# A change to a kernel

A Trainium2 kernel in raw Bass. Each change is traced through the code before it is run; then its result is given, and at the end why.

## The inputs

From the reference program:

~~~python
D_MODEL = 2048
BATCH = 1
SEQ = 256
DEPTH = 1
CHUNK = 64
LEFT_CHUNKS = 8
BAND = LEFT_CHUNKS + 1
N_HEADS = 16
HEAD_DIM = 64
ATTN_WIDTH = N_HEADS * HEAD_DIM
MAX_REL = 128
POOL_WINDOWS = (2, 4, 8, 16)
N_POOL_GROUPS = len(POOL_WINDOWS)
POOL_WIDTH = D_MODEL // 2
POOL_GROUP = POOL_WIDTH // N_POOL_GROUPS
IN_WIDTH = 3 * ATTN_WIDTH + POOL_WIDTH + 2 * D_MODEL
D_FF = ((8 * D_MODEL + 3 * 256 - 1) // (3 * 256)) * 256
EPS = 1e-6
NEG_INF = -1e30
D_MIX = D_MODEL
NSA_HEADS = 8
NSA_KV_HEADS = 2
NSA_GROUP = NSA_HEADS // NSA_KV_HEADS
NSA_HEAD_DIM = 128
NSA_WIDTH = NSA_HEADS * NSA_HEAD_DIM
NSA_KV_WIDTH = NSA_KV_HEADS * NSA_HEAD_DIM
CMP_BLOCK = 32
CMP_STRIDE = 16
SLC_BLOCK = 64
SLC_TOP_N = 16
WINDOW = 512
SLC_QBLK = 64
WIN_QBLK = 128
RWKV_WIDTH = D_MIX - NSA_WIDTH
RWKV_HEAD_DIM = 64
RWKV_HEADS = RWKV_WIDTH // RWKV_HEAD_DIM
DECAY_LORA = 64
AAA_LORA = 64
SHIFT_COLS = 3 * RWKV_WIDTH + DECAY_LORA + AAA_LORA
NUM_BUCKETS = 32
MAX_DISTANCE = 1024
def setup_inputs(seed=0):
    out = dict(first_inputs(seed))
    for name, value in second_inputs(seed + 1).items():
        if name != "x":
            out[name + "_2"] = value
    return out
def setup_inputs(seed=0):
    import zlib
    import numpy as np
    out = dict(_drawn_inputs(seed))
    spreads = {}
    factors = {'norm_mix': 3.164,
     'rel_bias': 4.624,
     'pool_scale': 3.52,
     'cmp_pos_k_2': 27.11,
     'cmp_pos_v_2': 3.566,
     'rwkv_ln_b_2': 3.88,
     'norm_ffn': 8.0}
    for name, (base, spread) in spreads.items():
        noise = np.random.default_rng([zlib.crc32(name.encode()), seed]).standard_normal(out[name].shape)
        drawn = base * np.exp(spread * noise) if base else spread * noise
        out[name] = __import__('jax').numpy.asarray(drawn.astype(out[name].dtype))
    for name, factor in factors.items():
        out[name] = (out[name] * factor).astype(out[name].dtype)
    return out
~~~

## The kernel

This version passes the check below. Parts that the changes do not touch are left out, as marked.

~~~python
import math
from contextlib import ExitStack
import numpy as np
import concourse.bass as bass
from concourse import mybir
ALU = mybir.AluOpType
ACT = mybir.ActivationFunctionType
AX = mybir.AxisListType.X
F32 = mybir.dt.float32
F32R = mybir.dt.float32r
P = 128
S = 256
TT = S // P
# ... lines 14 to 77 left out
def program(nc, a, out):
    with ExitStack() as ctx:
        sems = {}
        def sem(name):
            if name not in sems:
                sems[name] = ctx.enter_context(nc.semaphore(name))
            return sems[name]
        BASE = 16640
        cursor = [BASE]
        def at(name, shape, dt=F32, offset=None):
            if offset is None:
                offset = cursor[0]
                size = 4 * int(np.prod(shape[1:]))
                cursor[0] += -(-size // 32) * 32
                assert cursor[0] <= 229368, (name, cursor[0])
            return nc.alloc_sbuf_tensor_at(name, shape, dt, offset=offset)
        class Region:
            def __init__(self, start, size):
                self.start, self.at, self.end = start, start, start + size
            def __call__(self, name, shape, dt=F32):
                size = -(-4 * int(np.prod(shape[1:])) // 32) * 32
                assert self.at + size <= self.end, (name, self.at + size - self.end)
                t = at(name, shape, dt, self.at)
                self.at += size
                return t
        resid = at("resid", [P, TT, D])
        XT0 = cursor[0]
        xT_hi = at("xT_hi", [P, KT, S], F32R)
        xT_lo = at("xT_lo", [P, KT, S], F32R)
        raw = at("raw", [P, RAW_SLOTS, BLK])
        w_hi = at("w_hi", [P, SPLIT_SLOTS, BLK], F32R)
        w_lo = at("w_lo", [P, SPLIT_SLOTS, BLK], F32R)
        Z0 = cursor[0]
        cursor[0] += 65536
# ... lines 112 to 122 stand in the diff
        F0 = cursor[0]
        FSZ = 229368 - F0
        qkvu = at("qkvu", [P, TT, 4096], F32, Z0)
        gate = at("gate", [P, TT, 2 * D], F32, Z0 + 32768)
        mT_hi = at("mT_hi", [P, KT, S], F32R, Z0)
        mT_lo = at("mT_lo", [P, KT, S], F32R, Z0 + 16384)
        actT = at("actT", [P, FKT, S], F32, Z0)
        z2 = at("z2", [P, TT, N2], F32, Z0)
        scaled = at("scaled", [P, TT, D], F32, OY0)
        oy = at("oy", [P, TT, D], F32, OY0)
        r = Region(OY0, 16384)
        relb = r("relb", [P, 2, 256])
        qst = r("qst", [P, TT, P])
        kst = r("kst", [P, TT, P])
        vst = r("vst", [P, TT, P])
        qkT = r("qkT", [P, 2, S])
        prob = r("prob", [P, 2, 384])
        probT = r("probT", [P, 2, 384])
        r = Region(OY0, 16384)
        g_act = r("g_act", [P, TT, CC])
        h_act = r("h_act", [P, TT, CC])
        m_tmp = r("m_tmp", [P, TT, CC])
        r = Region(F0, FSZ)
        smax = r("smax", [P, 4])
        ssum = r("ssum", [P, 4])
        rowp = r("rowp", [P, 2, S])
# ... lines 149 to 165 left out
        fin_gain = at("fin_gain", [P, D], F32, XT0)
# ... lines 167 to 179 left out
        pT2 = at("pT2", [P, 2, 384], F32, r.at)
# ... lines 181 to 187 left out
        q2 = r("q2", [P, TT, P])
        q2T = r("q2T", [P, S])
        pr = r("pr", [P, 2, 384])
        prc = r("prc", [P, TT, 16])
        mx2 = r("mx2", [P, 3, TT])
        sm2 = r("sm2", [P, 3, TT])
        pcT = r("pcT", [16, S])
        r = Region(XT0, 32768)
        bv = r("bv", [P, TT, 1024])
        masks = r("masks", [P, 11, P])
        l2 = r("l2", [P, 1024])
        l2s = r("l2s", [P, P])
        lora = r("lora", [P, S])
        ar = r("ar", [P, TT, 2, P])
        bT = r("bT", [P, TT, P])
        kTt = r("kTt", [P, TT, P])
        tokm = r("tokm", [P, TT, 4, P])
        snap = r("snap", [P, 4, P])
        AtT = r("AtT", [P, TT, P])
        Ml1 = r("Ml1", [P, 4, P])
        r = Region(Z0, 10240)
        Mm = r("Mm", [P, 4, 4, P])
        Ml0 = r("Ml0", [P, 4, P])
        r = Region(Z0 + 4 * N2, 10240)
        TX = r("TX", [P, 2, 4, P])
# ... lines 213 to 218 stand in the diff
        wa = r("wa", [P, 2, S])
        Pc = r("Pc", [P, 4, 65])
        iP = r("iP", [P, S])
        kkn = r("kkn", [P, S])
        tmpf = r("tmpf", [P, S])
        zero64 = r("zero64", [P, 64])
        W1 = r("W1", [P, TT, 2, 64])
        Uu = r("Uu", [P, TT, 2, 64])
        bon = r("bon", [P, TT, 2])
        st16 = r("st16", [P, 2, TT, 16])
        free = z2[:, :, C_R:C_R + 3072].rearrange("p t (x n) -> p t x n", x=3)
        shift_gated, gain_gated, ysq = free[:, :, 0, :], free[:, :, 1, :], free[:, :, 2, :]
        sig_a, sig_b = shift_gated, gain_gated
        lnw, lnb = free[:, 0, 2, :], free[:, 1, 2, :]
        y2 = at("y2", [P, TT, D], F32, Z0)
        post_gain = at("post_gain", [P, D], F32, Z0 + 16384)
        ysc = at("ysc", [P, TT, D], F32, XT0)
        ps = ctx.enter_context(nc.psum_tensor("ps", [P, 8, 512], F32))
        rel_dram = nc.dram_tensor("rel_row_dram", (16, 384), F32, kind="Internal").ap()
        rel_rows = nc.dram_tensor("rel_rows_dram", (P, 16, 384), F32, kind="Internal").ap()
        buck_rows = nc.dram_tensor("buck_rows_dram", (P, HN, 512), F32, kind="Internal").ap()
        buck_dram = nc.dram_tensor("buck_row_dram", (HN, 512), F32, kind="Internal").ap()
        landed = [sem(f"block_landed_{s}") for s in range(RAW_SLOTS)]
        hi_ready, block_split, block_used = sem("hi_ready"), sem("block_split"), sem("block_used")
        drained = [sem("acc_drained_0"), sem("acc_drained_1")]
        class Chain:
# ... lines 245 to 250 left out
            def loop(self, start, end, n):
                return ChainLoop(self, start, end, n)
# ... lines 253 to 310 left out
        def split_hi(act, b0, per, i, k):
# ... lines 312 to 314 left out
            nc.scalar.copy(w_hi[:, k % 2, :], raw[:, k % 4, :]).then_inc(hi_ready, 1)
# ... lines 316 to 321 left out
        def product_steps(eng, split, b0, per, i, ends, before={}):
# ... lines 323 to 329 left out
        def mm_block(pe, b0, per, i, k, hi, lo, kt0, bank, start, stop, width=CC):
# ... lines 331 to 397 left out
        def rms_dve(dve, link, n):
# ... lines 399 to 402 left out
            nc.vector.reciprocal(rinv[:, n % 2, :], stats[:, 2:4]).then_inc(sem("rinv_ready"), 1)
            dve.wait_ge(sem("rinv_ready"), n + 1)
        T0, T1, T2, T3 = 4, 5, 6, 7
        def shifted(rows, width):
            _, heads, pitch = rows.shape
            return bass.AP(tensor=rows.tensor, offset=P - 1, ap=[[heads * pitch - 1, P], [pitch, heads], [1, width]])
# ... lines 409 to 413 left out
        def rwkv_act(act, link):
# ... lines 415 to 418 left out
            nc.scalar.copy(fT[:, 0, 1:S + 1], ps[:, T0, 0:S]).then_inc(sem("lora_copied"), 1)
            act.wait_ge(sem("lora_mixed"), 1)
            nc.scalar.activation(lora[0:64, :], lora[0:64, :], ACT.Tanh).then_inc(sem("lora_ready"), 1)
            act.wait_ge(sem("rwkv_loaded"), 48)
            def stage(i):
                for x in range(3):
                    nc.scalar.copy(stg[:, :, x, :], z2[:, :, bass.ds(i * P + (C_R + 1024 * x), P)])\
                        .then_inc(sem("feat_staged"), 1)
                nc.scalar.copy(l2s[:], l2[:, bass.ds(i * P, P)]).then_inc(sem("l2_staged"), 1)
            def features(i):
                act.wait_ge(sem("feat_turned"), i + 1)
                nc.scalar.copy(fT[:, 0:2, 1:S + 1], ps[:, T0, :].rearrange("p (x n) -> p x n", x=2))\
                    .then_inc(sem("fT_ready"), 1)
                nc.scalar.copy(fT[:, 2, 1:S + 1], ps[:, T1, 0:S]).then_inc(sem("fT_ready"), 1)
            def exps(i):
                act.wait_ge(sem("lora_done"), i + 1)
                for x in range(2):
                    nc.scalar.activation(wa[:, x, :], ps[:, T2 + x, 0:S], ACT.Exp, scale=-1.0,
                                         bias=nw0a0[:, x, bass.ds(i, 1)]).then_inc(sem("wa_exp"), 1)
            def decay(i):
                act.wait_ge(sem("wa_sigmoid"), i + 1)
                nc.scalar.activation(wa[:, 0, :], wa[:, 0, :], ACT.Exp, scale=-HALF).then_inc(sem("decay_ready"), 1)
            def norm(i):
                act.wait_ge(sem("kk_summed"), i + 1)
                nc.scalar.activation(tmpf[:], ps[:, T0, 0:S], ACT.Sqrt).then_inc(sem("kk_norm"), 1)
            def pair(i, ahead):
# ... lines 445 to 450 stand in the diff
                    act.wait_ge(sem("x1_turned"), i * 2 + (h + 1))
                    nc.scalar.copy(Tm[:, 2 * h:2 * h + 2, :], ps[:, h, 0:S].rearrange("p (m n) -> p m n", m=2))\
                        .then_inc(sem("t1_ready"), 1)
                for lev in range(LEVELS):
                    for h in range(2):
                        act.wait_ge(sem("y_made"), i * (2 * LEVELS) + (2 * lev + h + 1))
                        nc.scalar.copy(Ym[:, 2 * h:2 * h + 2, :], ps[:, h, 0:S].rearrange("p (m n) -> p m n", m=2))\
                            .then_inc(sem("y_copied"), 1)
                    if ahead and lev < 4:
                        (features, exps, decay, norm)[lev](i + 1)
                    elif lev < 4:
                        if lev == 0:
                            act.wait_ge(sem("feat_staged"), 24)
                        c, t = ((C_ZA, sig_a), (C_ZB, sig_b))[lev // 2], lev % 2
                        nc.scalar.activation(c[1][:, t, :], z2[:, t, c[0]:c[0] + 1024], ACT.Sigmoid)\
                            .then_inc(sem("z_sig"), 1)
                act.wait_ge(sem("at_made"), i + 1)
                nc.scalar.copy(AtT[:], ps[:, 1, 0:S].rearrange("p (t n) -> p t n", t=TT)).then_inc(sem("at_ready"), 1)
            stage(0)
            for step in (features, exps, decay, norm):
                step(0)
            with act.Fori(0, 7) as i:
                pair(i, True)
            pair(7, False)
        def rwkv_dve(dve, link):
# ... lines 476 to 479 left out
            link(nc.vector.memset(Pc[:, :, 0:1], 1.0))
            link(nc.vector.memset(snap[:, 0, :], 0.0))
            link(nc.vector.tensor_scalar(nw0a0[:], par[:, 0:2, :], -1.0, None, ALU.mult))
            dve.sem_inc(sem("edges_set"), 1)
            dve.wait_ge(sem("lora_copied"), 1)
            link(nc.vector.tensor_tensor(lora[:], fT[:, 0, 0:S], fT[:, 0, 1:S + 1], ALU.subtract))
            link(nc.vector.scalar_tensor_tensor(lora[:], lora[:], mu[:, 24:25], fT[:, 0, 1:S + 1], ALU.mult, ALU.add))
            dve.sem_inc(sem("lora_mixed"), 1)
            dve.wait_ge(sem("rwkv_loaded"), 48)
            def shift(i):
                dve.wait_ge(sem("fT_ready"), i * 2 + 2)
                link(nc.vector.tensor_tensor(pf[:], fT[:, :, 0:S], fT[:, :, 1:S + 1], ALU.subtract))
                for x in range(3):
                    link(nc.vector.scalar_tensor_tensor(pf[:, x, :], pf[:, x, :], mu[:, bass.ds(i + 8 * x, 1)],
                                                        fT[:, x, 1:S + 1], ALU.mult, ALU.add))
                link(nc.vector.tensor_scalar(kkn[:], pf[:, 1, :], par[:, 2, bass.ds(i, 1)], None, ALU.mult))
                link(nc.vector.tensor_tensor(tmpf[:], kkn[:], kkn[:], ALU.mult))
                dve.sem_inc(sem("kk_squared"), 1)
            def sigmoids(i):
                dve.wait_ge(sem("wa_exp"), i * 2 + 2)
                link(nc.vector.tensor_scalar(wa[:], wa[:], 1.0, None, ALU.add))
                link(nc.vector.reciprocal(wa[:], wa[:]))
                dve.sem_inc(sem("wa_sigmoid"), 1)
            def normed(i):
                dve.wait_ge(sem("kk_norm"), i + 1)
# ... lines 505 to 516 stand in the diff
                    link(nc.vector.scalar_tensor_tensor(ar[:, t, 0, :].rearrange("p (c n) -> p c n", c=2), kv, -1.0,
# ... lines 518 to 525 stand in the diff
                link(nc.vector.tensor_tensor(kTt[:].rearrange("p t n -> p (t n)"), wa[:, 0, :], iP[:], ALU.mult))
# ... lines 527 to 532 stand in the diff
                                                 masks[:, 0:4, :], ALU.mult))
                dve.sem_inc(sem("m_masked"), 1)
                for h in range(2):
                    x = Xm[:, 2 * h:2 * h + 2, :]
                    link(nc.vector.tensor_tensor(x, Mm[:, 2 * h:2 * h + 2, 0, :],
                                                 masks[:, 4:5, :].broadcast_to([P, 2, P]), ALU.mult))
                    link(nc.vector.tensor_tensor(x, x, ident[:].unsqueeze(1).broadcast_to([P, 2, P]), ALU.add))
                    dve.sem_inc(sem("x1_ready"), 1)
                dve.wait_ge(sem("tok_turned"), i + 1)
                link(nc.vector.tensor_copy(tokm[:, 1, :, :], ps[:, T2, :].rearrange("p (x n) -> p x n", x=4)))
                dve.sem_inc(sem("tokm_ready_1"), 1)
                link(nc.vector.tensor_copy(bon[:], ps[:, T3, 0:4].rearrange("p (t h) -> p t h", t=TT)))
                dve.sem_inc(sem("bonus_read"), 1)
                for lev in range(LEVELS):
                    for h in range(2):
                        dve.wait_ge(sem("level_made"), i * (2 * LEVELS) + (2 * lev + h + 1))
                        if lev < LEVELS - 1:
                            x = TX[:, :, 2 * h:2 * h + 2, :].rearrange("p x m n -> p x (m n)")
                            d = ps[:, 2 + h, :].rearrange("p (x n) -> p x n", x=2)
                        else:
                            x = Xm[:, 2 * h:2 * h + 2, :].rearrange("p m n -> p (m n)")
                            d = ps[:, 2 + h, S:2 * S]
                        nc.vector.tensor_tensor(x, x, d, ALU.add).then_inc(sem("level_added"), 1)
                    if lev == 0:
                        dve.wait_ge(sem("tokm_ready_0"), i + 1)
                        for t in range(TT):
                            for hd in range(2):
                                nc.vector.tensor_scalar(bv[:, t, bass.ds(i * P + 64 * hd, 64)],
                                                        tokm[:, t, 3, 64 * hd:64 * hd + 64], bon[:, t, hd:hd + 1],
                                                        None, ALU.mult).then_inc(sem("bonus_ready"), 1)
                    if ahead and 1 <= lev <= 2:
# ... lines 564 to 569 stand in the diff
                dve.wait_ge(sem("w1_made"), i + 1)
                link(nc.vector.tensor_copy(W1[:].rearrange("p t h n -> p (t h n)"), ps[:, 2, 0:S]))
                for c in range(4):
                    t, rows = c // 2, slice(64 * (c % 2), 64 * (c % 2) + 64)
                    dve.wait_ge(sem("u_made"), i * 4 + (c + 1))
# ... lines 575 to 586 stand in the diff
                dve.wait_ge(sem("y_out_made"), i + 1)
                nc.vector.tensor_copy(oy[:, :, bass.ds(i * P + 1024, P)],
                                      ps[:, 1, 0:S].rearrange("p (t n) -> p t n", t=TT)).then_inc(sem("pair_done"), 1)
# ... lines 590 to 596 stand in the diff
            c = slice(512 * half, 512 * half + 512)
            y = oy[:, :, 1024 + 512 * half:1536 + 512 * half]
            yh = y.rearrange("p t (h n) -> p t h n", h=8)
            yq = ysq[:, :, c].rearrange("p t (h n) -> p t h n", h=8)
            mean, var = (st16[:, x, :, 8 * half:8 * half + 8] for x in range(2))
            wide = [P, TT, 8, 64]
            link(nc.vector.tensor_reduce(mean, yh, AX, ALU.add))
            link(nc.vector.tensor_scalar(mean, mean, 1.0 / 64, None, ALU.mult))
            link(nc.vector.tensor_tensor(yh, yh, mean.unsqueeze(3).broadcast_to(wide), ALU.subtract))
            link(nc.vector.tensor_tensor(yq, yh, yh, ALU.mult))
            link(nc.vector.tensor_reduce(var, yq, AX, ALU.add))
            link(nc.vector.tensor_scalar(var, var, 1.0 / 64, 64e-5, ALU.mult, ALU.add))
            dve.sem_inc(sem("gn_var"), 1)
            dve.wait_ge(sem("gn_root"), half + 1)
            link(nc.vector.reciprocal(var, var))
            link(nc.vector.tensor_tensor(yh, yh, var.unsqueeze(3).broadcast_to(wide), ALU.mult))
            link(nc.vector.tensor_tensor(y, y, gain_gated[:, :, c], ALU.mult))
            nc.vector.tensor_tensor(y, y, shift_gated[:, :, c], ALU.add).then_inc(sem("gn_done"), 1)
        def rwkv_pe(pe):
            for tok in range(TT):
                pe.wait_ge(drained[tok], 2 + Q_WOUT2)
            for tok in range(TT):
                tr = nc.tensor.transpose(ps[:, T0, tok * P:(tok + 1) * P], z2[:, tok, C_LORA:C_LORA + P], ident[:])
            tr.then_inc(sem("lora_turned"), 1)
            pe.wait_ge(sem("lora_ready"), 1)
            def turn_features(i):
                pe.wait_ge(sem("feat_staged"), i * 3 + 3)
                for x in range(3):
                    for tok in range(TT):
                        c = (x % 2) * S + tok * P
                        tr = nc.tensor.transpose(ps[:, T0 + x // 2, c:c + P], stg[:, tok, x, :], ident[:])
                tr.then_inc(sem("feat_turned"), 1)
            def low_rank(i):
                pe.wait_ge(sem("l2_staged"), i + 1)
                nc.tensor.matmul(ps[:, T2, 0:S], l2s[0:64, :], lora[0:64, :], start=True, stop=True)
                nc.tensor.matmul(ps[:, T3, 0:S], l2s[64:128, :], lora[64:128, :], start=True, stop=True)\
                    .then_inc(sem("lora_done"), 1)
            def kk_sums(i):
                pe.wait_ge(sem("kk_squared"), i + 1)
                nc.tensor.matmul(ps[:, T0, 0:S], masks[:, 10, :], tmpf[:], start=True, stop=True)\
                    .then_inc(sem("kk_summed"), 1)
            def pair(i, ahead):
                pe.wait_ge(sem("features_ready"), i + 1)
                for tok in range(TT):
                    for x, src in enumerate((ar[:, tok, 0, :], bT[:, tok, :], kTt[:, tok, :],
                                             pf[:, 2, tok * P:(tok + 1) * P])):
                        nc.tensor.transpose(ps[:, T1 + tok, x * P:(x + 1) * P], src, ident[:])
                for tok in range(TT):
# ... lines 645 to 650 stand in the diff
                            h = slice(64 * hd, 64 * hd + 64)
                            mm = nc.tensor.matmul(ps[:, 2 * tok + hd, c:c + S], src[h, tok, :],
                                                  ar[h, tok, :, :].rearrange("p x n -> p (x n)"), start=True, stop=True)
                mm.then_inc(sem("m_made"), 1)
                for h in range(2):
                    pe.wait_ge(sem("x1_ready"), i * 2 + (h + 1))
                    for m in range(2):
                        tr = nc.tensor.transpose(ps[:, h, m * P:(m + 1) * P], Xm[:, 2 * h + m, :], ident[:])
                    tr.then_inc(sem("x1_turned"), 1)
                if ahead:
                    pe.wait_ge(sem("tokm_ready_0"), i + 1)
                    pe.wait_ge(sem("bonus_read"), i + 1)
                    turn_features(i + 1)
                    low_rank(i + 1)
                for lev in range(LEVELS):
                    Ml = (Ml0, Ml1)[lev % 2]
                    pe.wait_ge(sem("level_ready"), i * LEVELS + (lev + 1))
                    for h in range(2):
                        if lev:
                            pe.wait_ge(sem("level_added"), i * (2 * LEVELS) + (2 * lev + h - 1))
                        else:
                            pe.wait_ge(sem("t1_ready"), i * 2 + (h + 1))
                        for m in range(2):
                            mm = nc.tensor.matmul(ps[:, h, m * P:(m + 1) * P], Ml[:, 2 * h + m, :],
                                                  Tm[:, 2 * h + m, :], start=True, stop=True)
                        mm.then_inc(sem("y_made"), 1)
# ... lines 677 to 684 left out
                    if ahead and lev == 2:
                        kk_sums(i + 1)
                for m in range(4):
                    h = slice(64 * (m % 2), 64 * (m % 2) + 64)
                    mm = nc.tensor.matmul(ps[:, 0, m * 64:(m + 1) * 64], Mm[:, m, 2, :], tokm[:, m // 2, 3, h],
                                          start=True, stop=True)
                mm.then_inc(sem("w0_made"), 1)
                pe.wait_ge(sem("level_added"), i * (2 * LEVELS) + 2 * LEVELS)
                for m in range(4):
                    h = slice(64 * (m % 2), 64 * (m % 2) + 64)
                    mm = nc.tensor.matmul(ps[h, 1, (m // 2) * P:(m // 2 + 1) * P], tokm[:, m // 2, 0, h], Xm[:, m, :],
                                          start=True, stop=True)
                mm.then_inc(sem("at_made"), 1)
                pe.wait_ge(sem("w0_ready"), i + 1)
                for m in range(4):
                    mm = nc.tensor.matmul(ps[:, 2, m * 64:(m + 1) * 64], Xm[:, m, :], Uu[:, m // 2, m % 2, :],
                                          start=True, stop=True)
                mm.then_inc(sem("w1_made"), 1)
                pe.wait_ge(sem("at_ready"), i + 1)
                for c in range(4):
                    t, rows = c // 2, slice(64 * (c % 2), 64 * (c % 2) + 64)
                    if c:
                        pe.wait_ge(sem("s_ready"), i * 3 + c)
                    nc.tensor.matmul(ps[:, 0, 0:P], AtT[:, t, :], snap[:, c, :], start=True, stop=True)\
                        .then_inc(sem("u_made"), 1)
                    pe.wait_ge(sem("u_ready"), i * 4 + (c + 1))
                    if c < 3:
                        nc.tensor.matmul(ps[:, 3, 0:P], tokm[rows, t, 1, :],
# ... lines 713 to 722 stand in the diff
                        o = ps[:, 1, t * P + 64 * hd:t * P + 64 * hd + 64]
                        nc.tensor.matmul(o, Mm[:, 2 * t + hd, 1, :], Uu[:, t, hd, :], start=False, stop=False,
                                         skip_group_check=True)
                        mm = nc.tensor.matmul(o, Mm[:, 2 * t + hd, 3, :], tokm[:, t, 3, h], start=False, stop=True,
                                              skip_group_check=True)
                mm.then_inc(sem("y_out_made"), 1)
            turn_features(0)
            low_rank(0)
            kk_sums(0)
            with pe.Fori(0, 7) as i:
                pair(i, True)
            pair(7, False)
        block = ctx.enter_context(nc.Block())
        @block.sync
        def _(sp):
            for j in range(4):
                sp.dma_start(resid[:, :, j * CC:(j + 1) * CC], a["x"][0].rearrange("(t p) n -> p t n", p=P)
                             [:, :, j * CC:(j + 1) * CC]).then_inc(sem(f"x_loaded_{j}"), 16)
            for phase, n, per in STREAMS:
                if n:
                    with sp.Fori(0, n) as i:
                        for k in range(per):
                            stream(sp, i, phase, k)
                else:
                    for k in range(per):
# ... lines 748 to 816 left out
        def _(act):
# ... lines 818 to 820 left out
            for name in ("norm_ffn", "pre_norm_g_2", "pool_scale", "rwkv_w0_2", "rwkv_a0_2",
# ... lines 822 to 825 left out
                rows = v.shape[0] // P
                act.dma_start(par_rows[row:row + rows, :], v.rearrange("(k p) -> k p", p=P))\
                    .then_inc(sem("params_loaded"), 16)
                row += rows
# ... lines 830 to 860 left out
            def stage_k(n):
                nc.scalar.copy(kst[:], qkvu[:, :, bass.ds(n * P + 1024, P)]).then_inc(sem("k_staged"), 1)
            def begin(c):
                def f(i):
# ... lines 865 to 876 left out
                    nc.scalar.copy(qkT[:].rearrange("p x n -> p (x n)"), ps[:, T0, :]).then_inc(sem("qkT_ready"), 1)
                    nc.scalar.copy(vst[:], qkvu[:, :, bass.ds(n * P + 2048, P)]).then_inc(sem("v_staged"), 1)
                    if c == 0:
                        nc.scalar.copy(ust[:], qkvu[:, :, bass.ds(i * S + (3072 - 4 * S), S)])\
# ... lines 881 to 901 left out
            def probs_back(c):
                def f(i):
                    act.wait_ge(sem("probs_turned"), i * 2 + (c - 7))
                    nc.scalar.copy(probT[:, 0, :], ps[:, T2, 0:384]).then_inc(sem("pT_ready_0"), 1)
                return f
            def finish(c, bank):
                def f(i):
                    gates(bank, c * CC)(i)
                    act.wait_ge(sem("pv_done"), i * 2 + (c - 7))
                    nc.scalar.copy(qkvu[:, :, bass.ds(i * S + (c * P - 8 * P), P)],
# ... lines 912 to 924 left out
            for j in range(4):
                dst, src = branch_inputs(xT_hi, j)
                nc.scalar.copy(dst, src).then_inc(sem("inputs_hi"), 1)
            def merged_hi(i, back):
                for j in range(4):
                    act.wait_ge(sem("merged_turned"), i * 4 + (j + 1 - 4 * back))
                    nc.scalar.copy(mT_hi[:, bass.ds(i * 4 + (j - 4 * back), 1), :].rearrange("p a n -> p (a n)")
# ... lines 932 to 950 left out
            def hidden_back(i, back=1):
                act.wait_ge(sem("hidden_turned"), i + (1 - back))
                for j in range(2):
# ... lines 954 to 957 left out
                    nc.scalar.copy(dst, ps[:, T0 + j, :].rearrange("p (k n) -> p k n", k=2))\
# ... lines 959 to 963 left out
            def stage_hi(i, k):
# ... lines 965 to 968 left out
                nc.scalar.copy(aT_hi[:, k % 2, :], src).then_inc(sem("hidden_hi"), 1)
# ... lines 970 to 996 left out
            for j in range(2):
                act.wait_ge(sem("keys_turned"), j + 1)
                nc.scalar.copy(KTs[:, j, :, :], ps[:, T0 + j, :].rearrange("p (g n) -> p g n", g=2))\
# ... lines 1000 to 1012 left out
            nc.scalar.copy(kcT[:, 0:30], ps[:, 2, 0:30]).then_inc(sem("kcT_ready"), 1)
            def begin(c):
                def f(i):
# ... lines 1016 to 1020 left out
                    nc.scalar.copy(q2T[:], ps[:, T0, 0:S]).then_inc(sem("q2T_ready"), 1)
# ... lines 1022 to 1034 left out
            def probs_back(c):
                def f(i):
                    act.wait_ge(sem("probs2_turned"), i * 2 + (c - LEAD2 + 1))
                    nc.scalar.copy(pT2[:, 0, :], ps[:, T1, 0:384]).then_inc(sem("pT2_ready_0"), 1)
                    nc.scalar.copy(pcT[0:NCMP, :], ps[0:NCMP, T3, 0:S]).then_inc(sem("pT2_ready_0"), 1)
                return f
            def finish(c):
                def f(i):
# ... lines 1043 to 1045 left out
                    nc.scalar.copy(oy[:, :, bass.ds(n * P, P)],
# ... lines 1047 to 1063 left out
            act.wait_ge(sem("gates_applied"), 1)
            turned_to_hi(act, 3 * KT, None, range(8))
            root(0)
            for c in range(4):
                for k in range(4):
                    if 4 * c + k + 2 < 16:
                        split_hi(act, B_WOUT2, 4, c, k + 2)
                    if c == 0 and k == 0:
                        turned_to_hi(act, 3 * KT, None, range(8, 12))
                    if c == 0 and k == 1:
                        root(1)
                        turned_to_hi(act, 3 * KT, None, range(12, KT))
                chunk_done(act, B_WOUT2, 4, c, 3)
                nc.scalar.copy(y2[:, 0, c * CC:(c + 1) * CC], ps[:, 2 * (c % 2), :]).then_inc(drained[0], 1)
            act.wait_ge(drained[1], 2 + 72)
            act.wait_ge(drained[0], 2 + 72)
            rms_act(act, y2, ysc, 4)
        @block.vector
        def _(dve):
            link = Chain(dve, "dve_chain")
            dve.sem_inc(block_split, RAW_SLOTS)
            dve.sem_inc(block_used, SPLIT_SLOTS)
            dve.sem_inc(drained[0], 2)
            dve.sem_inc(drained[1], 2)
            dve.sem_inc(sem("relb_used"), 1)
            dve.sem_inc(sem("pool_mixed"), 1)
# ... lines 1090 to 1095 stand in the diff
            dve.wait_ge(sem("params_ready"), 1)
            turned_to_lo(dve, 0, 0, range(8))
            split_lo(dve, B_WIN, 0, 0, 0)
            turned_to_lo(dve, 0, 0, range(8, KT))
            split_lo(dve, B_WIN, 0, 0, 1)
            dve.wait_ge(sem("params_turned"), 2)
            nc.vector.tensor_copy(per_feature[:, KT:121], ps[:, 1, 0:121 - KT]).then_inc(sem("params_ready"), 1)
            dve.wait_ge(sem("params_ready"), 2)
            dve.wait_ge(sem("rel_turned"), 1)
            nc.vector.tensor_copy(relT[:, 0:2, :], ps[:, 2, 0:32].rearrange("p (k n) -> p k n", k=2))\
                .then_inc(sem("relT_ready"), 1)
            nc.vector.tensor_copy(relT[0:1, 2, :], ps[0:1, 2, 32:48]).then_inc(sem("relT_ready"), 1)
            dve.wait_ge(sem("rows_made"), 1)
            nc.vector.tensor_copy(rel_row[:], ps[0:16, T0, 0:384]).then_inc(sem("rel_row_ready"), 1)
            dve.wait_ge(sem("bucket_loaded"), 48)
            nc.vector.tensor_tensor(buck_row[:], ps[0:HN, T1, :], future[:], ALU.add).then_inc(sem("buck_row_ready"), 1)
            rms_dve(dve, link, 0)
            def store(bank, col):
                def f(i):
                    nc.vector.tensor_scalar(qkvu[:, 1, bass.ds(i * 2 * CC + col, CC)], ps[:, bank + 1, :],
                                            rinv[:, 0, 1:2], None, ALU.mult).then_inc(drained[1], 1)
                return f
            with dve.Fori(0, 4) as i:
                product_steps(dve, split_lo, B_WIN, 8, i, {3: store(0, 0), 7: store(2, CC)})
            for tok in range(TT):
                dve.wait_ge(drained[tok], 2 + 8)
# ... lines 1122 to 1124 left out
            def softmax(c, last):
                def f(i):
# ... lines 1127 to 1140 left out
                    link(nc.vector.reciprocal(ssum[:], ssum[:]))
# ... lines 1142 to 1161 left out
            with link.loop(4, 7, 10) as i:
# ... lines 1163 to 1275 left out
            dve.sem_inc(sem("windows_ready"), 1)
            dve.wait_ge(sem("gate_exp"), 2)
            link(nc.vector.tensor_scalar(gsig[:], gsig[:], 1.0, None, ALU.add))
            link(nc.vector.reciprocal(gsig[:], gsig[:]))
# ... lines 1280 to 1283 left out
            link(nc.vector.reciprocal(hexp[:, :, 0:30], hexp[:, :, 0:30]))
# ... lines 1285 to 1288 left out
            dve.sem_inc(sem("vc_ready"), 1)
# ... lines 1290 to 1292 left out
            def softmaxes(c, last):
                def f(i):
# ... lines 1295 to 1317 left out
                    dve.wait_ge(sem("sums_kept"), n + 1)
                    link(nc.vector.reciprocal(sm2[:], sm2[:]))
                    gs = gsig[:].rearrange("p t (b h) -> p b t h", b=3)[:, :, :, bass.ds(n, 1)]
                    link(nc.vector.tensor_tensor(sm2[:], sm2[:], gs.rearrange("p b t a -> p b (t a)"), ALU.mult))
                    for b in range(3):
                        for qt in range(TT):
                            if b == 2:
                                seg = prc[:, qt, 0:NCMP]
                            else:
                                seg = pr[:, b, 0:P] if qt == 0 else pr[:, b, P:384]
                            nc.vector.tensor_scalar(seg, seg, sm2[:, b, qt:qt + 1], None, ALU.mult)\
                                .then_inc(sem("probs2_ready"), 1)
                return f
            def probs_back(c):
                def f(i):
                    dve.wait_ge(sem("probs2_turned"), i * 2 + (c - LEAD2 + 1))
                    nc.vector.tensor_copy(pT2[:, 1, :], ps[:, T2, 0:384]).then_inc(sem("pT2_ready_1"), 1)
                return f
            def with_nsa(i, last):
                product_steps(dve, split_lo, B_WIN2 + 4, 8, i, {3: store2(0, 0), 7: store2(2, CC)},
                              {1: [softmaxes(0, False)], 3: [probs_back(0)],
                               5: [softmaxes(1, last)], 7: [probs_back(1)]})
            stage_q2(0)
            with link.loop(3, 5, 20) as i:
                with_nsa(i, False)
            with_nsa(5, False)
# ... lines 1344 to 1350 stand in the diff
            for c in range(4):
                for k in range(4):
                    if 4 * c + k + 2 < 16:
                        split_lo(dve, B_WOUT2, 4, c, k + 2)
                    if c == 0 and k == 0:
                        turned_to_lo(dve, 3 * KT, None, range(8, 12))
                    if c == 0 and k == 1:
                        group_norm(dve, link, 1)
                        turned_to_lo(dve, 3 * KT, None, range(12, KT))
                chunk_done(dve, B_WOUT2, 4, c, 3)
                nc.vector.tensor_copy(y2[:, 1, c * CC:(c + 1) * CC], ps[:, 2 * (c % 2) + 1, :]).then_inc(drained[1], 1)
            rms_dve(dve, link, 4)
            dve.wait_ge(sem("post_gain_loaded"), 16)
            for tok in range(TT):
                link(nc.vector.scalar_tensor_tensor(y2[:, tok, :], y2[:, tok, :], rinv[:, 0, tok:tok + 1],
                                                    post_gain[:], ALU.mult, ALU.mult))
                nc.vector.tensor_tensor(y2[:, tok, :], y2[:, tok, :], resid[:, tok, :], ALU.add)\
                    .then_inc(sem("out_ready"), 1)
        @block.tensor
        def _(pe):
            pe.wait_ge(sem("ident_loaded"), 16)
            pe.wait_ge(sem("norm_mix_loaded"), 16)
            nc.tensor.transpose(ps[:, 0, 0:KT], mix_rows[:], ident[0:KT, 0:KT]).then_inc(sem("params_turned"), 1)
            for j in range(4):
                pe.wait_ge(sem(f"x_loaded_{j}"), 16)
                turn_rows(pe, resid, 0, range(4 * j, 4 * j + 4))
# ... lines 1377 to 1659 left out
~~~

## The check

Each version is built for the chip and then run in the instruction-level simulator with its race detector on. The run must end, and the outputs must be finite and agree with the reference within bounds. A version can fail by a data race, a semaphore race, a deadlock, NaN or inf, wrong values, a read of memory that it has not written, or a refusal by the build. The simulator fills memory that was never written with NaN and refuses most reads of bytes that still belong to an earlier tile.

## Change 1, to the kernel above

~~~diff
--- before.py
+++ after.py
@@ -112,11 +112,12 @@
         OY0 = cursor[0]
         cursor[0] += 16384
         ident = at("ident", [P, P])
-        per_feature = at("per_feature", [P, 121])
+        per_feature = at("per_feature", [P, 125])
         gains = per_feature[:, 0:48].rearrange("p (g k) -> p g k", g=3)
         pool_scale = per_feature[:, 48:56]
         par = per_feature[:, 56:96].rearrange("p (x k) -> p x k", x=5)
         mu = per_feature[:, 96:121]
+        Pend = per_feature[:, 121:125]
         nw0a0 = at("nw0a0", [P, 2, 8])
         stats = at("stats", [P, 4 + 2 * TT])
         rinv = stats[:, 4:8].rearrange("p (x t) -> p x t", x=2)
@@ -213,6 +214,7 @@
         Tm, Xm = TX[:, 0, :, :], TX[:, 1, :, :]
         Ym = r("Ym", [P, 4, P])
         stg = r("stg", [P, TT, 3, P])
+        rT = r("rT", [P, TT, P])
         r = Region(F0, FSZ)
         fT = r("fT", [P, 3, S + 1])
         pf = r("pf", [P, 3, S])
@@ -445,6 +447,7 @@
                 act.wait_ge(sem("tok_turned"), i + 1)
                 nc.scalar.copy(tokm[:, 0, :, :], ps[:, T1, :].rearrange("p (x n) -> p x n", x=4))\
                     .then_inc(sem("tokm_ready_0"), 1)
+                nc.scalar.copy(rT[:], ar[:, :, 1, :]).then_inc(sem("rT_ready"), 1)
                 if ahead:
                     stage(i + 1)
                 for h in range(2):
@@ -505,12 +508,12 @@
                 link(nc.vector.tensor_scalar(tmpf[:], tmpf[:], 1e-12, None, ALU.max))
                 link(nc.vector.reciprocal(tmpf[:], tmpf[:]))
                 link(nc.vector.tensor_tensor(kkn[:], kkn[:], tmpf[:], ALU.mult))
-            def pair(i, ahead):
+            def decays(i):
                 dve.wait_ge(sem("decay_ready"), i + 1)
                 for c in range(4):
                     link(nc.vector.tensor_tensor_scan(Pc[:, c, 1:65], wa[:, 0, 64 * c:64 * c + 64], zero64[:], 1.0,
                                                       ALU.mult, ALU.add))
-                link(nc.vector.reciprocal(iP[:].rearrange("p (c n) -> p c n", c=4), Pc[:, :, 1:65]))
+            def scaled_ar(i):
                 for t in range(TT):
                     kv = kkn[:, t * P:(t + 1) * P].rearrange("p (c n) -> p c n", c=2)
                     rv = pf[:, 0, t * P:(t + 1) * P].rearrange("p (c n) -> p c n", c=2)
@@ -518,8 +521,11 @@
                                                         Pc[:, 2 * t:2 * t + 2, 0:64], ALU.mult, ALU.mult))
                     link(nc.vector.tensor_tensor(ar[:, t, 1, :].rearrange("p (c n) -> p c n", c=2), rv,
                                                  Pc[:, 2 * t:2 * t + 2, 1:65], ALU.mult))
+            def scaled_b(i):
+                link(nc.vector.reciprocal(iP[:].rearrange("p (c n) -> p c n", c=4), Pc[:, :, 1:65]))
                 link(nc.vector.tensor_tensor(kkn[:], kkn[:], wa[:, 1, :], ALU.mult))
                 link(nc.vector.tensor_tensor(bT[:].rearrange("p t n -> p (t n)"), kkn[:], iP[:], ALU.mult))
+            def scaled_k(i):
                 link(nc.vector.tensor_scalar(wa[:, 0, :], wa[:, 1, :], 1.0, par[:, 3, bass.ds(i, 1)],
                                              ALU.subtract, ALU.mult))
                 link(nc.vector.scalar_tensor_tensor(wa[:, 0, :], wa[:, 0, :], 1.0, pf[:, 1, :], ALU.add, ALU.mult))
@@ -527,6 +533,8 @@
                 link(nc.vector.scalar_tensor_tensor(tmpf[:], pf[:, 0, :], par[:, 4, bass.ds(i, 1)], wa[:, 0, :],
                                                     ALU.mult, ALU.mult))
                 dve.sem_inc(sem("features_ready"), 1)
+            def pair(i, ahead):
+                link(nc.vector.tensor_copy(Pend, Pc[:, :, 64]))
                 dve.wait_ge(sem("m_made"), i + 1)
                 for m in range(4):
                     link(nc.vector.tensor_tensor(Mm[:, m, :, :], ps[:, m, :].rearrange("p (x n) -> p x n", x=4),
@@ -564,6 +572,7 @@
                         (shift, sigmoids)[lev - 1](i + 1)
                 if ahead:
                     normed(i + 1)
+                    decays(i + 1)
                 dve.wait_ge(sem("w0_made"), i + 1)
                 link(nc.vector.tensor_copy(Uu[:].rearrange("p t h n -> p (t h n)"), ps[:, 0, 0:S]))
                 dve.sem_inc(sem("w0_ready"), 1)
@@ -575,12 +584,16 @@
                     nc.vector.tensor_tensor(Uu[rows, t, :, :].rearrange("p h n -> p (h n)"), ps[rows, 0, 0:P],
                                             W1[rows, t, :, :].rearrange("p h n -> p (h n)"), ALU.add)\
                         .then_inc(sem("u_ready"), 1)
+                    if ahead and c < 3:
+                        if c == 0:
+                            dve.wait_ge(sem("rT_ready"), i + 1)
+                        (scaled_ar, scaled_b, scaled_k)[c](i + 1)
                     if c < 3:
                         dve.wait_ge(sem("s_made"), i * 3 + (c + 1))
                         nc.vector.tensor_tensor(snap[:, c + 1, :], ps[:, 3, 0:P], snap[:, c, :], ALU.add)\
                             .then_inc(sem("s_added"), 1)
                         dve.wait_ge(sem("s_added"), i * 3 + (c + 1))
-                        nc.vector.scalar_tensor_tensor(snap[:, c + 1, :], snap[:, c + 1, :], Pc[:, c, 64:65],
+                        nc.vector.scalar_tensor_tensor(snap[:, c + 1, :], snap[:, c + 1, :], Pend[:, c:c + 1],
                                                        masks[:, 10, :], ALU.mult, ALU.mult)\
                             .then_inc(sem("s_ready"), 1)
                         dve.wait_ge(sem("s_ready"), i * 3 + (c + 1))
@@ -590,7 +603,11 @@
             shift(0)
             sigmoids(0)
             normed(0)
-            with link.loop(0, 7, 38) as i:
+            decays(0)
+            scaled_ar(0)
+            scaled_b(0)
+            scaled_k(0)
+            with link.loop(0, 7, 39) as i:
                 pair(i, True)
             pair(7, False)
         def group_norm(dve, link, half):
@@ -645,6 +662,7 @@
                     mm = nc.tensor.matmul(ps[:, T3, 2 * tok:2 * tok + 2], tmpf[:, tok * P:(tok + 1) * P],
                                           masks[:, 10, 0:P:64], start=True, stop=True)
                 mm.then_inc(sem("tok_turned"), 1)
+                pe.wait_ge(sem("pair_done"), i + 1)
                 for tok in range(TT):
                     for src, c in ((bT, 0), (kTt, S)):
                         for hd in range(2):
@@ -713,10 +731,11 @@
                                          Uu[rows, t, :, :].rearrange("p h n -> p (h n)"), start=True, stop=False)
                         nc.tensor.matmul(ps[:, 3, 0:P], tokm[rows, t, 2, :], tokm[rows, t, 3, :],
                                          start=False, stop=True).then_inc(sem("s_made"), 1)
+                pe.wait_ge(sem("rT_ready"), i + 1)
                 for t in range(TT):
                     for c in (2 * t, 2 * t + 1):
                         rows = slice(64 * (c % 2), 64 * (c % 2) + 64)
-                        nc.tensor.matmul(ps[rows, 1, t * P:(t + 1) * P], ar[:, t, 1, rows], snap[:, c, :],
+                        nc.tensor.matmul(ps[rows, 1, t * P:(t + 1) * P], rT[:, t, rows], snap[:, c, :],
                                          start=True, stop=False, skip_group_check=True)
                     for hd in range(2):
                         h = slice(64 * hd, 64 * hd + 64)
@@ -1090,6 +1109,7 @@
             dve.sem_inc(sem("pool_stored"), 2)
             dve.sem_inc(sem("att_stored"), 1)
             dve.sem_inc(sem("nsa_bias_used"), 1)
+            dve.sem_inc(sem("pair_done"), 1)
             dve.sem_inc(sem("nsa_out_ready"), 1)
             dve.wait_ge(sem("params_turned"), 1)
             nc.vector.tensor_copy(per_feature[:, 0:KT], ps[:, 0, 0:KT]).then_inc(sem("params_ready"), 1)
@@ -1344,7 +1364,7 @@
             with_nsa(6, True)
             product_steps(dve, split_lo, B_WIN2 + 4, 8, 7, {3: store2(0, 0), 7: store2(2, CC, N2 - 15 * CC)})
             rwkv_dve(dve, link)
-            dve.wait_ge(sem("pair_done"), 8)
+            dve.wait_ge(sem("pair_done"), 8 + 1)
             turned_to_lo(dve, 3 * KT, None, range(8))
             dve.wait_ge(sem("gates_applied"), 1)
             group_norm(dve, link, 0)
~~~

### Trace

1. The hunks, in order.
 - `per_feature` grows from 121 to 125 columns; `Pend` names columns 121:125.
 - `rT` [P, TT, P] joins the region at `Z0 + 4 * N2`.
 - ACT copies `ar[:, :, 1, :]` into `rT` and increments `rT_ready`.
 - DVE's pair prelude becomes `decays`, `scaled_ar`, `scaled_b`, `scaled_k`; the `iP` reciprocal moves into `scaled_b`.
 - `pair` begins with a copy of `Pc[:, :, 64]` to `Pend`.
 - `decays(i + 1)` follows `normed(i + 1)`.
 - The scaled parts for i+1 run in the c loop at c = 0, 1, 2; `snap` scales by `Pend`.
 - Four calls precede the loop; its count goes from 38 to 39.
 - PE waits `pair_done` before the M products (banks 0-3).
 - PE waits `rT_ready` and reads `rT` in the output product (bank 1).
 - DVE pre-increments `pair_done`; its final wait becomes 8 + 1.

2. Space. `per_feature` was 484 bytes, rounded to 512; 500 also rounds to 512, so `nw0a0` and all after it stay put. The region of 10240 bytes holds `TX` 4096, `Ym` 2048, `stg` 3072, then `rT` 1024, which is exactly 10240. The assert uses `<=`. `Pend` is first written by DVE's copy, and the loader writes only columns up to 121.

3. Does `rT` cover live data? Its bytes are columns 2304 to 2559 of z2 row 1. DVE writes row 1 in `store2`, ahead of `rwkv_dve`, and ACT writes `rT` only after `tok_turned`, which follows PE's wait on `features_ready`. DVE and PE users of the old columns are therefore earlier on the chain. Row 0's region is already used to the same end, by `Mm` 8192 plus `Ml0` 2048. The NSA readers are mostly in omitted lines; nothing printed reads these columns during the recurrence.

4. Chain count for one looped pair: `Pend` 1, M masks 4, `Xm` 4, `tokm` and `bon` 2, `shift` 6, `sigmoids` 2, `normed` 3, `decays` 4, W0 and W1 copies 2, `scaled_ar` 4, `scaled_b` 3, `scaled_k` 4. The sum is 39. Without `Pend` it is 38, agreeing with the old constant.

5. `pair_done` by hand. The start increment gives 1; pair 0 gives 2, pair 3 gives 5, pair 7 gives 9. PE's wait at pair 0 needs 1 and passes; at pair 4 it needs 5, which is pair 3 complete; at pair 7 it needs 8, which is pair 6 complete. DVE's final 9 is all eight. Every printed increment is DVE's. A wait in an omitted line cannot be judged.

6. Is anything in banks 0-3 overwritten early, now that `features_ready` for i+1 fires inside pair i? DVE reads bank 0 up to `u_ready` for c = 3, bank 2 before that, bank 3 up to the third `s_ready`, and bank 1 in the final `oy` copy. PE waits for the first three inside pair i, and the new `pe.wait_ge(sem("pair_done"), i + 1)` covers bank 1. ACT's `AtT` read of bank 1 ends before PE's `at_ready` wait.

7. Banks 5-7 are written before that wait, by the transposes and bonus products of pair i+1. Their readers are `features(i + 1)`, `exps(i + 1)`, and the pair-i `tokm` and `bon` copies. `scaled_k(i + 1)` is issued after `decays(i + 1)`, which waits `decay_ready`, which ACT raises after `features` and `exps`. The `tokm_ready_0` and `bonus_read` waits covered the others in pair i. This conflict does not arise.

8. Does the early refill of `ar` hit a reader? Pair i's transposes and M products finish by DVE's `m_made` wait. ACT's copy into `rT` finishes by `dve.wait_ge(sem("rT_ready"), i + 1)` before `scaled_ar`. The output product now reads `rT`. For i = 0 the wait needs 1, the first ACT copy; for i = 6 it needs 7. Pair 7 does no refill.

9. Does ACT refill `rT` or `tokm` for i+1 while PE's pair-i output products still read them? ACT waits `tok_turned` at i+2. That increment sits on a PE product issued after the output products; the tensor-engine page of the Trainium skill says matmuls start and complete in program order. So the older reads have finished. PE's own read waits `rT_ready` >= i+1.

10. The other refilled buffers. `bT` and `kTt` are last read by products ending in `m_made`. `tmpf` and `pf` of pair i are last read by PE before `tok_turned`, and DVE waited on that before `shift(i + 1)`. `wa` for i+2 is written by ACT only after `lora_done`, which follows PE's `features_ready` wait, hence after `scaled_k(i + 1)`.

11. `Pc`: `decays(i + 1)` overwrites column 64 before the c loop of pair i. The scale operand is now `Pend[:, c:c + 1]`, copied at the start of pair i before the overwrite. The pre-loop `decays(0)` supplies pair 0. The vector page of the Trainium skill warns that same-engine read after write needs a semaphore; the copy goes through `link`, as the count of 39 requires, and many waits intervene. The next copy to `Pend` follows the third `s_ready` wait. The values are pair i's.

12. Arithmetic order. `scaled_ar` reads `kkn` before `scaled_b` multiplies it by `wa[:, 1, :]`, as before. `iP` is made before both uses, after `normed` and `decays`. `scaled_k` reads `wa[:, 1, :]`, then fills `wa[:, 0, :]`, which the scans have already consumed. Shapes agree: `rT[:, t, rows]` is [128, 64], like the old operand, and `Pc[:, :, 64]` is [P, 4].

13. Cycles. At c = 0 DVE waits `rT_ready`, which ACT gives early in the pair from `tok_turned`. It then waits `s_made`, which PE issues after `u_ready` without waiting on the scaled parts. PE of pair i+1 waits `pair_done`, and DVE reaches it through `y_out_made`, issued in pair i. ACT needs only `tok_turned` meanwhile. No cycle forms.

14. The riskiest new access is `scaled_ar(i + 1)` writing `ar` during pair i, closed by DVE's `rT_ready` wait together with PE's move to `rT`. Bank 1 is closed by `pair_done`. What remains open is an omitted user of `pair_done` or of columns 2304 to 2559 of z2 row 1. The forecast is that the version passes.

Verdict before the run: it passes the check (chance of passing: 88 in 100).

### Result

The version passed the check.

## Why change 1 passed

A near version failed with a data race:

~~~text
PsumBankConflict: PSUM bank conflict (core 0): DVE READ(ps) and the earlier PE WRITE(ps) both use PSUM bank 1, partitions 0-31, and nothing orders them: the earlier instruction is PE instruction #7958 and engine DVE is only synchronized with PE instructions through #7944.
Prior Instruction I-7588 :  PE Matmult out=[dt.float32@ps_set+768:[[4096, 128], [1, 256]]] in=[dt.float32@ar_124_set+32768:[[512, 64], [1, 256]], dt.float32@kTt_126_set+16384:[[256, 64], [1, 128]]] start_tensor_calc=True stop_tensor_calc=True tile_size=(64, 128) tile_position=(64, 0) 
[cut]
~~~

From that version to this one:

~~~diff
--- before.py
+++ after.py
@@ -663,4 +663,5 @@
                                           masks[:, 10, 0:P:64], start=True, stop=True)
                 mm.then_inc(sem("tok_turned"), 1)
+                pe.wait_ge(sem("pair_done"), i + 1)
                 for tok in range(TT):
                     for src, c in ((bT, 0), (kTt, S)):
@@ -1109,4 +1110,5 @@
             dve.sem_inc(sem("att_stored"), 1)
             dve.sem_inc(sem("nsa_bias_used"), 1)
+            dve.sem_inc(sem("pair_done"), 1)
             dve.sem_inc(sem("nsa_out_ready"), 1)
             dve.wait_ge(sem("params_turned"), 1)
@@ -1363,5 +1365,5 @@
             product_steps(dve, split_lo, B_WIN2 + 4, 8, 7, {3: store2(0, 0), 7: store2(2, CC, N2 - 15 * CC)})
             rwkv_dve(dve, link)
-            dve.wait_ge(sem("pair_done"), 8)
+            dve.wait_ge(sem("pair_done"), 8 + 1)
             turned_to_lo(dve, 3 * KT, None, range(8))
             dve.wait_ge(sem("gates_applied"), 1)
~~~

The change lets DVE raise `features_ready` for pair i+1 inside pair i's c loop, before DVE's closing read of bank 1 for pair i, the `nc.vector.tensor_copy(oy[...], ps[:, 1, 0:S]...)`. PE can then go on to pair i+1, whose M products write `ps[:, 2 * tok + hd, c:c + S]`, banks 0 to 3. Formerly `features_ready` came from the start of the next pair's DVE work, after that copy in DVE's program and after later `link` instructions whose waits cover it, so the old order kept that copy ahead of the next M products.

The line that keeps it right is `pe.wait_ge(sem("pair_done"), i + 1)`, fed by the copy's `.then_inc(sem("pair_done"), 1)` and offset by the initial `dve.sem_inc(sem("pair_done"), 1)`.

The near version has the copy's increment but lacks the wait and the initial increment, and its final wait is for 8; its message names a DVE read and an earlier PE write in bank 1, with nothing ordering them. The printed prior instruction reads `ar` and `kTt`, so it is an M product; the DVE read, which the message does not name, is the `oy` copy: the only other printed DVE read of bank 1 in a pair is the mask product, and that one waits `m_made`, which follows the M products.

The rule is the PSUM page's: two engines may not touch one bank and quadrant at once. The message applies the same rule.

On a chip. No chip run of this version is shown, and a pass in the simulator leaves that open.

The trace in hindsight. The forecast was right. Step 6 decided it: it asks who still reads banks 0-3 once `features_ready` fires early, and finds that only `pair_done` covers the `oy` read of bank 1. Step 5 counts the semaphore correctly: 1 at the start, 9 after pair 7. Step 4's 39 recounts: 1+4+4+2+6+2+3+4+2+4+3+4. Step 2's 10240 bytes recount: 4096+2048+3072+1024.

Step 3 leaned on omitted NSA readers of columns 2304 to 2559 of z2 row 1 and step 5 on omitted users of `pair_done`; the pass shows that neither fails this check.

To carry over. When a producer's ready signal is moved ahead of that engine's last read of a PSUM bank, list every bank the released engine writes next and find the wait that covers each remaining reader.
